# A change to a kernel

A Trainium2 kernel in raw Bass. Each change is traced through the code before it is run; then its result is given, and at the end why.

## The inputs

From the reference program:

~~~python
D_MODEL = 1024
BATCH = 1
SEQ = 256
DEPTH = 2
HEAD_DIM = 64
MOBA_HEADS = (D_MODEL // 2) // HEAD_DIM
MOBA_WIDTH = MOBA_HEADS * HEAD_DIM
DIFF_HEADS = (D_MODEL // 2) // (2 * HEAD_DIM)
DIFF_V_DIM = 2 * HEAD_DIM
DIFF_WIDTH = DIFF_HEADS * DIFF_V_DIM
MIX_WIDTH = MOBA_WIDTH + DIFF_WIDTH
IN_WIDTH = 3 * MOBA_WIDTH + 3 * DIFF_WIDTH
MOBA_BLOCK = 256
MOBA_TOPK = 3
MOBA_Q_CHUNK = 64
DENSE_Q_BLOCK = 128
ROPE_THETA = 500000.0
ROPE_DIM = HEAD_DIM // 4
D_FF = -(-(8 * D_MODEL) // (3 * 256)) * 256
N_MOD = 6
EPS = 1e-6
N_MEM = 256
D_MIX = D_MODEL
SB_HEADS = 8
SB_HEAD_DIM = (D_MIX // 2) // SB_HEADS
SB_WIDTH = SB_HEADS * SB_HEAD_DIM
SB_BLOCK = 128
RET_HEADS = 4
RET_HEAD_DIM = (D_MIX // 2) // RET_HEADS
RET_WIDTH = RET_HEADS * RET_HEAD_DIM
RET_CHUNK = 128
ROPE_BASE = 10000.0
IN_COLS = 3 * SB_WIDTH + 4 * RET_WIDTH
XA_HEADS = 4
XA_HEAD_DIM = D_MODEL // XA_HEADS
PEER_HEADS = 8
PEER_NKEYS = 128
PEER_N_EXPERTS = PEER_NKEYS * PEER_NKEYS
PEER_DQ = 256
def setup_inputs(seed=0):
    out = dict(first_inputs(seed))
    for name, value in second_inputs(seed + 1).items():
        if name != "x":
            out[name + "_2"] = value
    return out
def setup_inputs(seed=0):
    import zlib
    import numpy as np
    out = dict(_drawn_inputs(seed))
    spreads = {}
    factors = {'norm_mix': 3.203,
     'moba_q_norm': 5.181,
     'moba_k_norm': 5.237,
     'moba_out_norm': 3.075,
     'diff_q_norm': 4.977,
     'diff_k_norm': 4.772,
     'diff_subln': 3.96,
     'norm_ffn': 3.014,
     'mix_norm_2': 3.706,
     'sb_norm_2': 4.706,
     'ret_norm_2': 6.039,
     'xa_norm_2': 8.0,
     'mem_norm_2': 8.0,
     'peer_norm_2': 10.475,
     'final_norm_2': 31.993}
    for name, (base, spread) in spreads.items():
        noise = np.random.default_rng([zlib.crc32(name.encode()), seed]).standard_normal(out[name].shape)
        drawn = base * np.exp(spread * noise) if base else spread * noise
        out[name] = __import__('jax').numpy.asarray(drawn.astype(out[name].dtype))
    for name, factor in factors.items():
        out[name] = (out[name] * factor).astype(out[name].dtype)
    return out
~~~

## The kernel

This version passes the check below. Parts that the changes do not touch are left out, as marked.

~~~python
import math
from contextlib import ExitStack
import numpy as np
import concourse.bass as bass
from concourse import mybir
P = 128
F32 = mybir.dt.float32
F32R = mybir.dt.float32r
U32 = mybir.dt.uint32
BF16 = mybir.dt.bfloat16
F16 = mybir.dt.float16
I32 = mybir.dt.int32
# ... lines 13 to 16 left out
D = 1024
DEPTH = 2
# ... lines 19 to 32 left out
    def mark(self, key):
        self.n += self.by
        if not self.known:
            self.value[key] = self.n
        return self.sem, self.by
    def at(self, key):
        return self.sem, self.value[key] if self.known else 1
    def has(self, key):
        return key in self.value
class Counting:
    def step(self, *a, **k):
        return self
# ... lines 45 to 50 left out
    def wait_ge(self, sem, value):
        if self.past.get(sem, 0) < value:
            self.past[sem] = value
            self.e.wait_ge(sem, value)
# ... lines 55 to 59 left out
    def take(self, key, b):
        if b is None:
            b = 4 + self.turn % 4
            self.turn += 1
        before = self.held.get(b)
        self.held[b] = key
        self.where[key] = b
        return b, before
# ... lines 68 to 72 left out
    def step(self, k):
        done, self.made = self.made, list(range(self.n, min(32, self.n + k)))
        self.n += len(self.made)
        return done, self.made
def lists(a):
    def wunits(name, l, n):
        return [("w", a[name][l, i]) for i in range(n)]
    def munits(l, c):
        return [("m", a["wmod"][l, c, k], l, c, k) for k in range(8)]
# ... lines 82 to 87 left out
        return o + ms
# ... lines 89 to 95 stand in the diff
        return o
    units = []
    ffn = []
    for l in range(DEPTH):
        g = [(("w", a["wgate"][l, i]), ("w", a["wup"][l, i]), ("w", a["wdown"][l, i])) for i in range(11)]
        o = [g[0][0], g[0][1]]
# ... lines 102 to 109 stand in the diff
        units += [wunits("win2", l, 14)[i] for i in (0, 2, 1, 3, *range(4, 14))] + wunits("wout2", l, 4)
# ... lines 111 to 114 left out
def program(nc, a, out):
    ctx = ExitStack()
    signals = []
    def signal(name, by=1):
        s = Signal(ctx.enter_context(nc.semaphore(name)), by)
        signals.append(s)
        return s
    base = 16512
    arena = ctx.enter_context(nc.sbuf_tensor("arena", [P, (229344 - base) // 4], F32))
    def at(name, off, n, dt):
        return nc.alloc_sbuf_tensor_at(name, [P, n], dt, offset=base + off)
# ... lines 126 to 132 left out
    AG = at("big", 73728, 32768, F32)
    HIDH = at("hidh", 73728 + 4 * 30720, 1024, F32R)
    HIDL = at("hidl", 73728 + 4 * 31744, 1024, F32R)
    MTH = at("mth", 73728 + 4 * 28672, 2048, F32R)
    MTL = at("mtl", 73728 + 4 * 30720, 2048, F32R)
    SM = at("small", 204800, 2000, F32)
    IDNB = at("idnb", 204800 + 4 * 1888, 128, BF16)
    MASKB = at("maskb", 204800 + 4 * 1816, 128, BF16)
    IOTAH = at("iotah", 204800 + 4 * 1888, 128, F16)
    bank = [ctx.enter_context(nc.psum_tensor(f"bank{i}", [P, 512], F32)) for i in range(8)]
    banks = Banks()
    def psum(key):
        return bank[banks.where.get(key, 0)]
    def ag(o, n):
        return AG[:, o:o + n]
# ... lines 148 to 154 left out
                        for n, o in (("ti", 256), ("tj", 512), ("ghi", 768), ("glo", 1464)))
# ... lines 156 to 165 stand in the diff
    DG = [SM[:, 256:512], SM[:, 512:768]]
    MACC = ag(6144, 2048)
    GR = [ag(2048 + 2048 * l, 2048) for l in range(DEPTH)]
    SIDE = [ag(13312, UN), ag(15360, UN)]
    XA = ag(0, 2048)
    MEM = ag(19456, 2048)
# ... lines 172 to 177 left out
    XN = ag(9216, 2048)
    TMP = ag(11264, 2048)
    ROPE = ag(10496, 512)
    PRQ, PRV, QKT, PR, PTR, OO = 13312, 17408, 19456, 23552, 25088, 26624
    LAMB = ag(13312, 512)
    XN2 = ag(2048, 2048)
    CST, DT, TN = 6144, 7168, 8704
    SBQ, SBK, RQ, RK, RT = 8960, 9984, 11008, 12032, 13056
# ... lines 186 to 192 left out
    units = lists(a)
# ... lines 194 to 199 left out
    order_of = {u: (main, i, NRAW) for i, u in enumerate(main)}
# ... lines 201 to 207 stand in the diff
    first, n = {}, 0
    for name, count in stages:
        first[name] = n
# ... lines 211 to 218 left out
    before = {x: ends[y] for x, y in zip(chain[1:] + ["end"], chain)}
    jobs = {}
# ... lines 221 to 232 stand in the diff
    d_back = [signal(f"back{t}", 16) for t in range(2)]
    d_out = [signal(f"out{i}", 16) for i in range(4)]
    unit, hi_read, turned, scored, valued, modsum, gated = (signal(x) for x in (
        "pe_unit", "pe_hi_read", "pe_turned", "pe_scored", "pe_valued", "pe_modsum", "pe_gated"))
    hi, took_a, squared, part_hi, a_set, a_soft = (signal(x) for x in (
        "act_hi", "act_took", "act_squared", "act_part_hi", "act_setup", "act_soft"))
    lo, took_v, part_lo, mac, v_set, normal, v_soft, roped_v, top, hot = (signal(x) for x in (
        "dve_lo", "dve_took", "dve_part_lo", "dve_mod", "dve_setup", "dve_norm", "dve_soft", "dve_rope", "dve_top",
# ... lines 241 to 246 stand in the diff
        on.wait_ge(d_raw[slot[u][1]].sem, 16 * (i // n + 1))
    def fence(on, stage):
        on.wait_ge(*lo.at(min(before[stage] + 1, total - 1)))
        if stage == ("mix2", 0):
# ... lines 251 to 256 stand in the diff
            on.wait_ge(*(p_add if i < 2 else normal).at((*stage, "x", i)))
        else:
            on.wait_ge(*took_v.at(("y", *stage, i)))
# ... lines 260 to 277 left out
    def tensor(e, on):
        used = [0]
        def clear(key, b=None):
            b, held = banks.take(key, b)
            if took_a.has(held):
                on.wait_ge(*took_a.at(held))
            if took_v.has(held):
                on.wait_ge(*took_v.at(held))
            return b
# ... lines 287 to 308 stand in the diff
                modulation(*jobs[k], low)
            used[0] += 1
            on.wait_ge(*hi.at(k))
            return k
        def a_unit(key, H, L, ready, between=None, b=None):
# ... lines 314 to 330 left out
            for n in range(2):
                for q in range(8):
                    m = e.matmul(o[n], w[:, q, c[n]], H[:, q * 256:(q + 1) * 256], start=False, stop=q == 7,
# ... lines 334 to 340 stand in the diff
                    clear(keys[t], b[t])
            h, w = whi(k).rearrange("p (k n) -> p k n", k=4), wlo(k).rearrange("p (k n) -> p k n", k=4)
            for pair in range(2):
                ready(2 * half + pair)
                for t in range(2):
                    for q in (2 * pair, 2 * pair + 1):
                        o = (half * 4 + q) * 256 + t * 128
                        e.matmul(psum(keys[t])[:, :], H[:, o:o + 128], h[:, q, :], start=half == 0 and q == 0,
                                 stop=False, skip_group_check=True)
# ... lines 350 to 355 stand in the diff
                    o = (half * 4 + q) * 256 + t * 128
# ... lines 357 to 406 left out
        def turn_all(name, src, dg):
            on.wait_ge(*normal.at((*name, "diag")))
            for q in range(4):
# ... lines 410 to 415 stand in the diff
# ... lines 416 to 423 left out
# ... lines 424 to 431 stand in the diff
                        turn(("m", l), q, MEM, DG[1], q)
                if nb >= 3:
# ... lines 434 to 453 stand in the diff
# ... lines 454 to 460 left out
            def values(i):
# ... lines 462 to 471 left out
                e.matmul(bank[o + 1][:, c:c + d], pt[:, 256:384], v[1], start=False, stop=True).then_inc(
# ... lines 473 to 482 stand in the diff
                    values(i - 3)
                if i >= 14:
                    out_part(("o1", l), OO, i - 14)
            def fill(f):
                if f < 4:
# ... lines 488 to 501 stand in the diff
# ... lines 502 to 714 left out
                def between():
                    for g in due:
                        gate(0, g)
# ... lines 718 to 735 left out
    def scalar(e, on):
        at, used = [0], [0]
        def upto(k):
            while at[0] <= min(k, total - 1):
                j = at[0]
                at[0] += 1
                u = place_of[j]
                landed(on, u)
                if j >= NSP:
# ... lines 745 to 761 stand in the diff
            ss = ST[:, 16 * slot_:16 * slot_ + 4]
            for i in range(4):
                ready(i)
                if i >= 2:
                    on.wait_ge(*squared.at((*name, i - 2)))
                e.activation(junk[:, (i % 2) * 512:(i % 2 + 1) * 512], src[:, i * 512:(i + 1) * 512], ACT.Square,
                             scale=1.0 / 32, accum_out=ss[:, i:i + 1]).then_inc(*squared.mark((*name, i)))
        def turn_scaled(key, scale, H, free):
            on.wait_ge(*turned.at(key))
            free()
            for k in range(2):
                c = 2 * key[-1] + k
                e.activation(H[:, c * 256:(c + 1) * 256], psum(key)[:, k * 256:(k + 1) * 256], ACT.Copy,
# ... lines 775 to 788 stand in the diff
                        e.activation(TMP[:, c * 256:(c + 1) * 256], ps[:, k * 256:(k + 1) * 256], ACT.Identity,
                                     scale=scale[:, c:c + 1], bias=bias[:, c:c + 1]).then_inc(*took_a.mark((*name, q)))
# ... lines 791 to 795 left out
        def copy(dst, key, ready):
            ready()
            e.copy(dst, psum(key)[:, :]).then_inc(*took_a.mark(key))
# ... lines 799 to 812 left out
        last_h = [0]
        def first_mixer(l):
# ... lines 815 to 818 left out
            def query(n):
                for t in range(2):
# ... lines 821 to 825 left out
                    e.activation(dst, psum(key)[:, :].rearrange("p (c n) -> p c n", c=4), ACT.Copy,
# ... lines 827 to 839 stand in the diff
                    query(nb - 3)
# ... lines 841 to 866 left out
            def turn_weights(i):
                key = ("pt", l, i)
                on.wait_ge(*turned.at(key))
                if i >= 4:
# ... lines 871 to 876 stand in the diff
                if f >= 4:
                    key = ("K", l, f - 4)
                    e.copy(ag(PRQ + (f - 4) * 512, 512), psum(key)[:, :]).then_inc(*took_a.mark(key))
                    return
                for t in range(2):
                    key = ("V", l, f // 2, t)
                    e.copy(ag(PRQ + 2048 + t * 1024 + f // 2 * 512, 512), psum(key)[:, :]).then_inc(*took_a.mark(key))
# ... lines 884 to 909 stand in the diff
# ... lines 910 to 914 left out
        def feed_forward(l):
            name = ("ffn", l)
# ... lines 917 to 923 stand in the diff
                    upto(k + 2)
# ... lines 925 to 1059 left out
        def peer(l):
# ... lines 1061 to 1100 left out
                split_weights(v + 1)
# ... lines 1102 to 1113 stand in the diff
        for l in range(DEPTH):
# ... lines 1115 to 1118 left out
    def vector(e, on):
        at, used = [0], [0]
# ... lines 1121 to 1132 left out
        def modulate(u, l, c, k):
            r, co = slot[u][0], COND[:, k:k + 1]
            landed(on, u)
            if k == 0:
                on.wait_ge(*a_set.at("cond"))
# ... lines 1138 to 1144 stand in the diff
            e.scalar_tensor_tensor(MACC, r, co, MACC, ALU.mult, ALU.add).then_inc(*mac.mark((l, c, k)))
        made = set()
        def columns(l, c):
# ... lines 1148 to 1165 stand in the diff
            if k in jobs:
                columns(*jobs[k])
            upto(k + 1)
            return k
        def inverse(name, slot_):
            c = 16 * slot_
            on.wait_ge(*squared.at((*name, 3)))
            e.scalar_tensor_tensor(ST[:, c + 4:c + 6], ST[:, c:c + 4:2], EPS, ST[:, c + 1:c + 4:2], ALU.add,
                                   ALU.add).then_inc(*normal.mark((*name, "sum")))
        def diag(name, slot_, free):
            inverse(name, slot_)
            on.wait_ge(*inv.at(name))
            on.wait_ge(*d_const.at(0))
            free()
            for i in range(2):
                e.tensor_scalar(DG[slot_][:, i * 128:(i + 1) * 128], IDN, ST[:, 16 * slot_ + 6 + i:16 * slot_ + 7 + i],
                                None, ALU.mult).then_inc(*normal.mark((*name, "diag")))
        def rest(key, scale, H, L):
            ps = psum(key)
            on.wait_ge(*took_a.at(key))
            for k in range(2):
                c = 2 * key[-1] + k
                sl = slice(c * 256, (c + 1) * 256)
                e.scalar_tensor_tensor(L[:, sl], ps[:, k * 256:(k + 1) * 256], scale[:, c:c + 1], H[:, sl].bitcast(F32),
                                       ALU.mult, ALU.subtract).then_inc(*took_v.mark(key))
# ... lines 1191 to 1204 stand in the diff
                        e.tensor_scalar(TMP[:, c * 256:(c + 1) * 256], psum(key)[:, k * 256:(k + 1) * 256],
                                        scale[:, c:c + 1], bias[:, c:c + 1], ALU.mult, ALU.add).then_inc(
# ... lines 1207 to 1209 left out
        def add(stage, gate):
            late = []
            for i in range(4):
# ... lines 1213 to 1215 left out
                if gate is None:
# ... lines 1217 to 1223 stand in the diff
                xs = ag(1024 + (i % 2) * 512, 512)
                on.wait_ge(*took_v.at(("y", *stage, i)))
# ... lines 1226 to 1251 left out
                e.tensor_tensor(m3[:, :, 1], m3[:, :, 0], scale, ALU.mult).then_inc(*v_soft.mark((*key, "nb")))
            else:
                e.tensor_scalar(m3[:, :, 1], m3[:, :, 0], -scale, None, ALU.mult).then_inc(*v_soft.mark((*key, "nb")))
# ... lines 1255 to 1258 left out
        def first_mixer(l):
# ... lines 1260 to 1263 left out
                    fence(on, name)
# ... lines 1265 to 1271 stand in the diff
                q = ag(PRQ + n * 1024, 1024).rearrange("p (t n d) -> p t n d", t=2, n=8)
# ... lines 1273 to 1282 left out
                    e.tensor_scalar(QS[:, x:x + 16], rs, 0.125, None, ALU.mult).then_inc(*roped_v.mark((l, n, "scale")))
                    e.tensor_scalar(QN[:, x:x + 16], rs, -0.125, None, ALU.mult).then_inc(*roped_v.mark((l, n, "scale")))
# ... lines 1285 to 1297 left out
# ... lines 1298 to 1306 stand in the diff
                    rope(nb - 1)
# ... lines 1308 to 1334 left out
            def combine(i):
# ... lines 1336 to 1351 left out
                for j, (c0, c1) in enumerate(spans):
# ... lines 1353 to 1362 stand in the diff
                if i == 10:
# ... lines 1364 to 1367 left out
# ... lines 1368 to 1373 stand in the diff
                                        ri[:, :, t].unsqueeze(2).broadcast_to([P, 8, 64]), ALU.mult).then_inc(
# ... lines 1375 to 1389 left out
        def feed_forward(l):
            name = ("ffn", l)
# ... lines 1392 to 1398 stand in the diff
                    upto(k + 2)
# ... lines 1400 to 1584 left out
            e.tensor_scalar(u2, bp, 15, None, ALU.bitwise_and).then_inc(*top.mark((l, "col", t)))
# ... lines 1586 to 1766 left out
        def lambda_sums():
            lv = LAMB.rearrange("p (l a b d) -> p l a b d", l=2, a=2, b=2)
            on.wait_ge(*d_lam.at(0))
            for l in range(2):
                e.tensor_tensor(LP[:, l * 128:(l + 1) * 128].rearrange("p (a d) -> p a d", a=2), lv[:, l, :, 0],
                                lv[:, l, :, 1], ALU.mult).then_inc(*v_set.mark("lam products"))
            on.wait_ge(*v_set.at("lam products"))
            e.tensor_reduce(LS, LP.rearrange("p (a d) -> p a d", a=4), X, ALU.add).then_inc(*v_set.mark("lam"))
# ... lines 1775 to 1788 left out
        on.wait_ge(*d_c1.at(0))
        e.tensor_copy(MASKB[:, :], MASK).then_inc(*v_set.mark("masks"))
# ... lines 1791 to 1800 stand in the diff
# ... lines 1801 to 1811 left out
    def gpsimd(e, on):
        def inverse(name, slot_):
            c = 16 * slot_
            on.wait_ge(*v_set.at("ones"))
            on.wait_ge(*normal.at((*name, "sum")))
            e.tensor_tensor(ST[:, c + 6:c + 8], ST[:, c + 4:c + 6], NHALF[:, 0:2], ALU.pow).then_inc(*inv.mark(name))
# ... lines 1818 to 1821 left out
        def add(stage):
            for i in range(2):
                xs = ag(i * 512, 512)
                on.wait_ge(*took_v.at(("y", *stage, i)))
                e.tensor_tensor(xs, TMP[:, i * 512:(i + 1) * 512], xs, ALU.add).then_inc(*p_add.mark((*stage, "x", i)))
        def first_mixer(l):
# ... lines 1828 to 1835 stand in the diff
                    *inv.mark(("q", l, nb)))
# ... lines 1837 to 1874 left out
        def peer(l):
            inverse(("peer", l), 0)
            for t in range(2):
                for w in range(2):
                    on.wait_ge(*top.at((l, "pick", t, w)))
                    on.wait_ge(*top.at((l, "tif", t)))
                    for h in range(8):
# ... lines 1882 to 1887 stand in the diff
# ... lines 1888 to 1893 left out
    def sync(e, on):
        at, used = [0], [0]
        def fetch(order, i, n):
# ... lines 1897 to 1905 left out
            e.dma_start(slot[u][0], units[u][1]).then_inc(*d_raw[slot[u][1]].mark(u))
        def upto(k):
# ... lines 1908 to 1934 stand in the diff
# ... lines 1935 to 1940 left out
            for _ in range(33):
                upto(take() + 2)
# ... lines 1943 to 1948 stand in the diff
# ... lines 1949 to 1952 left out
        def peer(l):
# ... lines 1954 to 1967 left out
# ... lines 1968 to 1983 stand in the diff
# ... lines 1984 to 1996 left out
    count = Counting()
# ... lines 1998 to 2014 left out
    c1 = np.concatenate([mask, np.tile(inv, (P, 1))], 1)
# ... lines 2016 to 2025 left out
    c2 = np.concatenate([cos, cos, -sin, sin, *dec, tneg, -np.ones((P, P))], 1)
    return c0.astype(np.float32), c1.astype(np.float32), c2.astype(np.float32)
def lay_out(v):
    v = {k: np.asarray(x) for k, x in v.items()}
    L = DEPTH
    asc = np.ascontiguousarray
# ... lines 2032 to 2040 left out
    c0, c1, c2 = tables()
    w = v["w_in"].reshape(L, D, 6, 512)[:, :, [0, 1, 3, 4, 2, 5]].reshape(L, D, 3072)
    w2 = v["w_in_2"]
    def halves(x):
        return x.reshape(L, D, 2, 2, 2, 64).transpose(0, 1, 2, 4, 3, 5).reshape(L, D, 512)
# ... lines 2046 to 2048 left out
    wkv = np.concatenate([a_form(v["xa_wkv_2"][:, :, 0:D]), b_form(v["xa_wkv_2"][:, :, D:2 * D])], 1)
    def col(x):
        return x.reshape(-1, P).T
    cols = []
    for l in range(L):
        cols += [col(v["norm_mix"][l]), col(v["norm_ffn"][l]),
                 col(np.concatenate([np.tile(v["moba_out_norm"][l], 8), np.tile(v["diff_subln"][l], 4)])),
                 col(v["mix_norm_2"][l]), col(np.concatenate([v["sb_norm_2"][l], v["ret_norm_2"][l]])),
# ... lines 2057 to 2063 stand in the diff
                                                               "diff_k_norm")])
    return {
        "const0": c0, "const1": c1, "const2": c2,
# ... lines 2067 to 2073 stand in the diff
        "wq": a_form(v["xa_wq_2"]), "wo": c_form(v["xa_wo_2"]), "pwq": a_form(v["peer_wq_2"]),
# ... lines 2075 to 2089 left out
~~~

## The check

Each version is built for the chip and then run in the instruction-level simulator with its race detector on. The run must end, and the outputs must be finite and agree with the reference within bounds. A version can fail by a data race, a semaphore race, a deadlock, NaN or inf, wrong values, a read of memory that it has not written, or a refusal by the build. The simulator fills memory that was never written with NaN and refuses most reads of bytes that still belong to an earlier tile.

## Change 1, to the kernel above

~~~diff
--- before.py
+++ after.py
@@ -89,7 +89,7 @@
     def first_mixer(l, after, ms):
         kv = wunits("wkv", l, 8)
         o = []
-        for i, w in enumerate(wunits("win", l, 12) + kv[4:] + kv[:4] + wunits("wout", l, 4)):
+        for i, w in enumerate(wunits("win", l, 12) + kv[4:] + (kv[:4] if l else []) + wunits("wout", l, 4)):
             o.append(w)
             for _ in range(after.count(i)):
                 o.append(ms.pop(0))
@@ -102,8 +102,9 @@
         for i in range(1, 11):
             o += [g[i][0], g[i][1], g[i - 1][2]]
         ffn.append(o + [g[10][2]])
-    units += munits(0, 0)
-    units += first_mixer(0, [2, 4, 6, 8, 9, 10, 11, 12, 15, 15, 16, 16, 17, 18, 19, 20], munits(0, 1) + munits(0, 2))
+    m0, k0 = munits(0, 0), wunits("wkv", 0, 8)
+    units += [m0[0], m0[1], k0[0], m0[2], k0[1], m0[3], m0[4], k0[2], m0[5], m0[6], m0[7], k0[3]]
+    units += first_mixer(0, [0, 2, 4, 6, 8, 9, 10, 11, 13, 13, 14, 14, 15, 15, 16, 17], munits(0, 1) + munits(0, 2))
     units += ffn[0][0:1] + spread(ffn[0][1:], munits(1, 0) + munits(1, 1))
     units += first_mixer(1, [2, 5, 8, 11, 13, 15, 17, 19], munits(1, 2)) + ffn[1]
     for l in range(DEPTH):
@@ -156,10 +157,10 @@
     COLS = SM[:, 1024:1152]
     CC = SM[:, 1152:1160]
     COND = SM[:, 1160:1168]
-    MODC = SM[:, 1168:1232]
-    GQ = SM[:, 1232:1240]
+    MODC = SM[:, 1168:1264]
+    GQ = SM[:, 1264:1272]
     NLAM = SM[:, 1952:1954]
-    ONES = SM[:, 1240:1368]
+    ONES = SM[:, 1272:1274]
     NHALF = SM[:, 1368:1400]
     ST = SM[:, 1400:1880]
     QS, QN = ST[:, 224:256], ST[:, 256:288]
@@ -201,7 +202,8 @@
     order_of.update({u: (side, i, 2) for i, u in enumerate(side)})
     stages = []
     for l in range(DEPTH):
-        stages += [(("win", l), 12), (("kv", l), 8), (("wout", l), 4), (("ffn", l), 33)]
+        stages += [] if l else [(("mem", 0), 4)]
+        stages += [(("win", l), 12), (("kv", l), 8 if l else 4), (("wout", l), 4), (("ffn", l), 33)]
     for l in range(DEPTH):
         stages += [(("win2", l), 14), (("wout2", l), 4)]
         stages += [(("wq", l), 4), (("wo", l), 4), (("pwq", l), 8), (("pu", l), 64), (("pv", l), 64)]
@@ -221,12 +223,13 @@
     for u, x in enumerate(units):
         if x[0] == "m" and x[4] == 7 and x[2:4] != (0, 0):
             jobs[sum(p < u for p in place_of) + 1] = x[2:4]
-    sums = {0: [(0, 0), (1, 1)], 1: [(1, 2)], 2: [(0, 3)]}
-    d_const, d_cols, d_c1, d_pos, d_rowg, d_lam, d_brow, d_gfin = (
-        signal(f"in_{x}", 16) for x in ("const", "cols", "c1", "pos", "rowg", "lam", "brow", "gfin"))
+    d_const, d_cols, d_c1, d_pos, d_rowg, d_lam, d_gfin = (
+        signal(f"in_{x}", 16) for x in ("const", "cols", "c1", "pos", "rowg", "lam", "gfin"))
+    d_gout, d_gate = signal("gate_out", 16), signal("gate_in", 16)
     d_x = [signal(f"in_x{t}", 16) for t in range(2)]
     d_mem = [signal(f"in_mem{t}", 16) for t in range(2)]
     d_raw = [signal(f"in_raw{i}", 16) for i in range(NRAW + 2)]
+    d_kout = signal("k_out", 16)
     d_kvout = [signal(f"kv_out{l}", 16) for l in range(DEPTH)]
     d_kv, d_k2, d_keys = signal("kv_in", 16), signal("in_const2", 16), signal("in_keys", 16)
     d_spill = [signal(f"spill{t}", 16) for t in range(2)]
@@ -241,6 +244,7 @@
         "dve_hot"))
     inv, p_add, p_keep, p_mul = (signal(x) for x in ("pool_inverse", "pool_add", "pool_keep", "pool_mul"))
     kv_scratch = [nc.dram_tensor(f"kvs{l}", [P, 4096], F32, kind="Internal").ap() for l in range(DEPTH)]
+    gate_rows = nc.dram_tensor("gs", [2 * DEPTH, D], F32, kind="Internal").ap()
     scratch = nc.dram_tensor("xs", [2 * P, D], F32, kind="Internal").ap()
     def landed(on, u):
         _, i, n = order_of[u]
@@ -251,6 +255,13 @@
             on.wait_ge(*d_kvout[1].at(1))
     def normed(on, name, q):
         on.wait_ge(*(part_lo if name[0] in ("mix1", "ffn") else took_v).at((*name, q)))
+    def shifts(l, c):
+        o = l * 48 + (0 if c == 0 else 24)
+        return MODC[:, o:o + 8], MODC[:, o + 8:o + 16]
+    def moved(on, l, c):
+        if c:
+            on.wait_ge(*took_v.at(("mc", l, 1)))
+        on.wait_ge(*took_v.at(("mc", l, c)))
     prior = dict(zip(chain[1:], chain))
     def added(on, stage, i):
         if stage[0] in ("mix1", "ffn"):
@@ -287,22 +298,10 @@
         def modulation(l, c, low):
             on.wait_ge(*mac.at((l, c, 7)))
             on.wait_ge(*v_set.at("ones"))
-            for half, what in sums[c]:
-                b = clear(("mc", l, what), half if low else None)
-                for q in range(8):
-                    m = e.matmul(bank[b][:, q:q + 1], MACC[:, half * 1024 + q * 128:half * 1024 + (q + 1) * 128],
-                                 ONES[:, 0:1], start=True, stop=True)
-                m.then_inc(*modsum.mark((l, what)))
-            if c:
-                half = 0 if c == 1 else 1
-                on.wait_ge(*d_brow.at((l, c)))
-                for q in range(2):
-                    b = clear(("mg", l, c - 1, q), 2 + q if low else None)
-                    x = (c - 1) * 1024 + q * 512
-                    e.matmul(bank[b][:, :], ONES, MACC[:, half * 1024 + q * 512:half * 1024 + (q + 1) * 512],
-                             start=True, stop=False)
-                    e.matmul(bank[b][:, :], ONES[0:1, :], GR[l][0:1, x:x + 512], start=False, stop=True).then_inc(
-                        *modsum.mark((l, "g", c - 1, q)))
+            b = clear(("mc", l, c), 0 if low else None)
+            for q in range(16):
+                m = e.matmul(bank[b][:, q:q + 1], MACC[:, q * 128:(q + 1) * 128], ONES[:, 0:1], start=True, stop=True)
+            m.then_inc(*modsum.mark((l, c)))
         def take(low=False):
             k = used[0]
             if k in jobs:
@@ -334,7 +333,7 @@
                                  skip_group_check=True)
             m.then_inc(*unit.mark(k))
             return k
-        def b_unit(keys, H, L, half, ready, low=False, b=(None, None)):
+        def b_unit(keys, H, L, half, ready, low=False, b=(None, None), between=None):
             k = take(low)
             if half == 0:
                 for t in range(2):
@@ -350,6 +349,8 @@
                         m = e.matmul(psum(keys[t])[:, :], L[:, o:o + 128], h[:, q, :], start=False, stop=False,
                                      skip_group_check=True)
             m.then_inc(*hi_read.mark(k))
+            if between is not None:
+                between()
             on.wait_ge(*lo.at(k))
             for t in range(2):
                 for q in range(4):
@@ -410,6 +411,10 @@
                 turn(name, q, src, dg)
         def first_mixer(l):
             name = ("mix1", l)
+            if l == 0:
+                turn_all(("m", 0), MEM, DG[1])
+                for i in range(4):
+                    a_unit(("K", 0, i), MTH, MTL, lambda q: normed(on, ("m", 0), q))
             turn_all(name, XA, DG[0])
             if l == 0:
                 modulation(0, 0, True)
@@ -424,8 +429,7 @@
             for nb in range(6):
                 keys = [("q", l, nb, t) for t in range(2)]
                 b_unit(keys, HTH, HTL, 0, lambda q: normed(on, name, q), True)
-                if nb == 2:
-                    on.wait_ge(*normal.at(("m", 0, "diag")))
+                if l and nb == 2:
                     for t in range(2):
                         on.wait_ge(*d_mem[t].at(l))
                     for q in range(4):
@@ -434,20 +438,23 @@
                     turn_query(nb - 3)
                 b_unit(keys, HTH, HTL, 1, lambda q: normed(on, name, q), True)
             turn_query(3)
-            def scores(nq, h):
-                b = clear(("s", l, nq, h))
+            def scores(nq, hs):
+                of = [bank[clear(("s", l, nq, h))] for h in hs]
                 on.wait_ge(*took_a.at(("qt", l, nq, 1)))
                 on.wait_ge(*took_a.at(("qt", l, nq + 1, 1)))
                 on.wait_ge(*v_set.at("masks"))
-                p0, c = 64 * (h % 2), h // 2
-                q = [AG[p0:p0 + 64, QKT + nq * 1024 + c * 256 + t * 128:][:, 0:128] for t in range(2)]
-                k = AG[p0:p0 + 64, QKT + (nq + 1) * 1024 + c * 256:][:, 0:256]
-                e.matmul(bank[b][:, 0:128], q[0], k[:, 0:128], start=True, stop=False)
-                e.matmul(bank[b][:, 0:128], IDNB[:, :], MASKB[:, :], start=False, stop=True)
-                e.matmul(bank[b][:, 128:256], q[1], k[:, 0:128], start=True, stop=True)
-                e.matmul(bank[b][:, 256:384], q[1], k[:, 128:256], start=True, stop=False)
-                e.matmul(bank[b][:, 256:384], IDNB[:, :], MASKB[:, :], start=False, stop=True).then_inc(
-                    *scored.mark(("s", l, nq, h)))
+                def rows(n, h, first, count):
+                    return AG[64 * (h % 2):64 * (h % 2) + 64, QKT + n * 1024 + h // 2 * 256 + first:][:, 0:count]
+                for o, h in zip(of, hs):
+                    e.matmul(o[:, 0:128], rows(nq, h, 0, 128), rows(nq + 1, h, 0, 128), start=True, stop=False,
+                             skip_group_check=True)
+                for o, h in zip(of, hs):
+                    e.matmul(o[:, 128:384], rows(nq, h, 128, 128), rows(nq + 1, h, 0, 256), start=True, stop=False,
+                             skip_group_check=True)
+                for o, h in zip(of, hs):
+                    e.matmul(o[:, :].rearrange("p (a n) -> p a n", a=2)[:, :, 0:128], IDNB[:, :],
+                             MASKB[:, :].unsqueeze(1).broadcast_to([P, 2, 128]), start=False, stop=True,
+                             skip_group_check=True).then_inc(*scored.mark(("s", l, nq, h)))
             def turn_weights(i):
                 b = clear(("pt", l, i))
                 if i < 8:
@@ -473,10 +480,9 @@
                     *valued.mark(("o", l, i)))
             def step(i):
                 if i < 8:
-                    scores(0, i)
+                    scores(0, (i,))
                 elif i < 12:
-                    scores(2, 2 * (i - 8))
-                    scores(2, 2 * (i - 8) + 1)
+                    scores(2, (2 * (i - 8), 2 * (i - 8) + 1))
                 if 2 <= i < 14:
                     turn_weights(i - 2)
                 if 3 <= i < 15:
@@ -488,14 +494,19 @@
                     def ready(q):
                         normed(on, ("m", l), q)
                         if q % 2:
-                            step(2 * f)
-                    b_unit([("V", l, f // 2, t) for t in range(2)], MTH, MTL, f % 2, ready, b=(2, 3))
+                            step(f * n)
+                    b_unit([("V", l, f // 2, t) for t in range(2)], MTH, MTL, f % 2, ready, b=(2, 3),
+                           between=None if l else lambda: step(f * n + 1))
                 else:
-                    a_unit(("K", l, f - 4), MTH, MTL, lambda q: normed(on, ("m", l), q), lambda: step(2 * f),
+                    a_unit(("K", l, f - 4), MTH, MTL, lambda q: normed(on, ("m", l), q), lambda: step(f * n),
                            (2, 3, 0, 1)[f - 4])
-                step(2 * f + 1)
-            for f in range(8):
+                if (f + 1) * n < 12 or l:
+                    step((f + 1) * n - 1)
+            n = 2 if l else 3
+            for f in range(8 if l else 4):
                 fill(f)
+            for i in range(16 if l else 11, 16):
+                step(i)
             project(("o1", l), ("mix1", l), OO)
         def out_part(name, o, q):
             on.wait_ge(*normal.at((*name, "scaled", q // 2)))
@@ -745,17 +756,9 @@
                     on.wait_ge(*hi_read.at(j - NSP))
                     on.wait_ge(*lo.at(j - NSP))
                 e.activation(whi(j), slot[u][0], ACT.Copy).then_inc(*hi.mark(j))
-        def gates(l, c):
-            for q in range(2 if c else 0):
-                key = ("mg", l, c - 1, q)
-                on.wait_ge(*modsum.at((l, "g", c - 1, q)))
-                e.copy(GR[l][:, (c - 1) * 1024 + q * 512:(c - 1) * 1024 + (q + 1) * 512],
-                       psum(key)[:, :]).then_inc(*took_a.mark(key))
         def take():
             k = used[0]
             used[0] += 1
-            if k in jobs:
-                gates(*jobs[k])
             upto(k + 1)
             return k
         def squares(name, slot_, src, junk, ready):
@@ -775,14 +778,13 @@
                              scale=scale[:, c:c + 1]).then_inc(*took_a.mark(key))
         def split(dst, src, key):
             e.activation(dst, src, ACT.Copy).then_inc(*part_hi.mark(key))
-        def turn_moved(name, l, what, free):
-            scale, bias = MODC[:, l * 32 + what * 8:l * 32 + what * 8 + 8], MODC[:, l * 32 + what * 8 - 8:l * 32 + what * 8]
+        def turn_moved(name, l, c2, free):
+            bias, scale = shifts(l, c2)
             for q in range(4):
                 if q % 2:
                     ps = psum((*name, q))
                     on.wait_ge(*turned.at((*name, q)))
-                    on.wait_ge(*took_v.at(("mc", l, what - 1)))
-                    on.wait_ge(*took_v.at(("mc", l, what)))
+                    moved(on, l, c2)
                     free()
                     for k in range(2):
                         c = 2 * q + k
@@ -827,13 +829,10 @@
                                  scale=GQ[:, l * 4 + n:l * 4 + n + 1]).then_inc(*took_a.mark(key))
             if l:
                 squares(name, 0, XA, XN[:, 0:1024], lambda i: (since(), added(on, prior[name], i)))
-            turn_moved(name, l, 1, lambda: l and on.wait_ge(*unit.at(last_h[0])))
+            turn_moved(name, l, 0, lambda: l and on.wait_ge(*unit.at(last_h[0])))
             for nb in range(6):
                 take()
-                if l == 0 and nb == 1:
-                    squares(("m", 0), 1, MEM, ag(9216, 1024), lambda i: (
-                        on.wait_ge(*squared.at(("mix1", 0, 3))), on.wait_ge(*d_mem[i // 2].at(0))))
-                if nb == 2:
+                if l and nb == 2:
                     for q in range(4):
                         turn_scaled(("m", l, q), COLS[:, l * 64 + 48:l * 64 + 56], MTH, since)
                 if nb >= 3:
@@ -871,6 +870,7 @@
                     on.wait_ge(*valued.at(("o", l, i - 4)))
                 since()
                 e.copy(ag(PTR + (i % 4) * 384, 384), psum(key)[:, 0:384]).then_inc(*took_a.mark(key))
+            n = 2 if l else 3
             def filled(f):
                 on.wait_ge(*unit.at(first["kv", l] + f))
                 on.wait_ge(*turned.at(("qt", l, 3, 1)))
@@ -884,26 +884,28 @@
             os = [ag(OO + t * 1024, 1024) for t in range(2)]
             for i in range(16):
                 if i == 11:
-                    filled(5)
+                    filled(5 if l else 3)
                 if i < 12:
                     score(i)
-                if i % 2 == 0:
+                if i % n == 0 and i // n < (8 if l else 4):
                     take()
                 if 2 <= i < 14:
                     turn_weights(i - 2)
-                if i in (3, 7, 9, 13):
-                    filled(i // 2)
+                if i in ((3, 7, 9, 13) if l else (5,)):
+                    filled(i // n)
                 if i == 10:
                     head_squares(("o1", l, 0), [o[:, 0:512] for o in os], [TMP[:, 0:512], TMP[:, 512:1024]],
                                  lambda t: on.wait_ge(*took_v.at(("o", l, t))))
                 if i >= 14:
                     out_parts(("o1", l), l, (i - 14,))
-            filled(7)
+            if l:
+                filled(7)
             upto(used[0] + 1)
             for t in range(2):
                 key = ("o", l, 2 + t)
                 on.wait_ge(*valued.at(("o", l, 11)))
                 since()
+                on.wait_ge(*d_kout.at(0))
                 e.copy(os[t][:, 512:1024], psum(key)[:, :]).then_inc(*took_a.mark(key))
             head_squares(("o1", l, 1), [o[:, 512:1024] for o in os], [TMP[:, 1024:1536], TMP[:, 1536:2048]],
                          lambda t: on.wait_ge(*took_a.at(("o", l, 2 + t))))
@@ -917,7 +919,7 @@
             def since():
                 fence(on, name)
             squares(name, 0, XA, XN[:, 0:1024], lambda i: (since(), added(on, prior[name], i)))
-            turn_moved(name, l, 3, lambda: on.wait_ge(*unit.at(last_h[0])))
+            turn_moved(name, l, 2, lambda: on.wait_ge(*unit.at(last_h[0])))
             def down(i):
                 k = take()
                 if i < 10:
@@ -1102,12 +1104,21 @@
             last_h[0] = k
         on.wait_ge(*d_cols.at(0))
         e.activation(COND, CC, ACT.Silu).then_inc(*a_set.mark("cond"))
-        squares(("mix1", 0), 0, XA, XN[:, 0:1024], lambda i: on.wait_ge(*d_x[i // 2].at(0)))
+        squares(("m", 0), 1, MEM, ag(10240, 1024), lambda i: on.wait_ge(*d_mem[i // 2].at(0)))
         on.wait_ge(*v_set.at("angle"))
         e.activation(ag(8992, 32), ag(8928, 32), ACT.Sin).then_inc(*a_set.mark("sin"))
         on.wait_ge(*v_set.at("lam"))
         e.activation(ST[:, 32:36], ST[:, 32:36], ACT.Exp).then_inc(*a_set.mark("lam"))
         upto(0)
+        for q in range(4):
+            turn_scaled(("m", 0, q), COLS[:, 48:56], MTH, lambda: on.wait_ge(*d_cols.at(0)))
+        for i in range(4):
+            k = take()
+            key = ("K", 0, i)
+            on.wait_ge(*unit.at(k))
+            e.copy(ag(OO + i * 512, 512), psum(key)[:, :]).then_inc(*took_a.mark(key))
+            if i == 1:
+                squares(("mix1", 0), 0, XA, XN[:, 0:1024], lambda i: on.wait_ge(*d_x[i // 2].at(0)))
         for l in range(DEPTH):
             first_mixer(l)
             feed_forward(l)
@@ -1138,7 +1149,6 @@
                 prev = {(0, 0): None, (0, 1): (0, 0), (0, 2): (0, 1), (1, 0): (0, 2), (1, 1): (1, 0), (1, 2): (1, 1)}[l, c]
                 if prev is not None:
                     columns(*prev)
-                    on.wait_ge(*modsum.at((prev[0], "g", prev[1] - 1, 1) if prev[1] else (prev[0], 1)))
                 e.tensor_scalar(MACC, r, co, None, ALU.mult).then_inc(*mac.mark((l, c, k)))
                 return
             on.wait_ge(*mac.at((l, c, k - 1)))
@@ -1148,18 +1158,16 @@
             if (l, c) in made:
                 return
             made.add((l, c))
-            for half, what in sums[c]:
-                key = ("mc", l, what)
-                dst = MODC[:, l * 32 + what * 8:l * 32 + what * 8 + 8]
-                on.wait_ge(*modsum.at((l, what)))
-                on.wait_ge(*d_cols.at(0))
-                if what in (0, 2):
-                    e.tensor_tensor(dst, psum(key)[:, 0:8], dst, ALU.add).then_inc(*took_v.mark(key))
-                else:
-                    g = COLS[:, l * 64 + (0 if what == 1 else 8):][:, 0:8]
-                    e.tensor_tensor(dst, psum(key)[:, 0:8], dst, ALU.add).then_inc(*normal.mark(key))
-                    on.wait_ge(*normal.at(key))
-                    e.scalar_tensor_tensor(dst, dst, 1.0, g, ALU.add, ALU.mult).then_inc(*took_v.mark(key))
+            key = ("mc", l, c)
+            dst = MODC[:, l * 48 + c * 16:l * 48 + c * 16 + 16]
+            on.wait_ge(*modsum.at((l, c)))
+            on.wait_ge(*d_cols.at(0))
+            e.tensor_tensor(dst, psum(key)[:, 0:16], dst, ALU.add).then_inc(*took_v.mark(key))
+            if c != 1:
+                g = COLS[:, l * 64 + 4 * c:l * 64 + 4 * c + 8]
+                scale = shifts(l, c)[1]
+                on.wait_ge(*took_v.at(key))
+                e.scalar_tensor_tensor(scale, scale, 1.0, g, ALU.add, ALU.mult).then_inc(*took_v.mark(key))
         def take():
             k = used[0]
             used[0] += 1
@@ -1191,14 +1199,13 @@
         def split(dst, src, high, key):
             on.wait_ge(*part_hi.at(key))
             e.tensor_tensor(dst, src, high.bitcast(F32), ALU.subtract).then_inc(*part_lo.mark(key))
-        def turn_moved(name, l, what, free):
-            scale, bias = MODC[:, l * 32 + what * 8:l * 32 + what * 8 + 8], MODC[:, l * 32 + what * 8 - 8:l * 32 + what * 8]
+        def turn_moved(name, l, c2, free):
+            bias, scale = shifts(l, c2)
             for q in range(4):
                 key = (*name, q)
                 if q % 2 == 0:
                     on.wait_ge(*turned.at(key))
-                    on.wait_ge(*took_v.at(("mc", l, what - 1)))
-                    on.wait_ge(*took_v.at(("mc", l, what)))
+                    moved(on, l, c2)
                     free()
                     for k in range(2):
                         c = 2 * q + k
@@ -1217,7 +1224,7 @@
                     e.tensor_tensor(xs, psum(key)[:, :], xs, ALU.add).then_inc(*took_v.mark(key))
                     continue
                 l, c, g = gate
-                on.wait_ge(*took_a.at(("mg", l, c, 1)))
+                on.wait_ge(*d_gate.at((l, c)))
                 e.tensor_tensor(TMP[:, i * 512:(i + 1) * 512], psum(key)[:, :], g[:, (i % 2) * 512:(i % 2 + 1) * 512],
                                 ALU.mult).then_inc(*took_v.mark(key))
             for i in (2, 3) if gate is not None else ():
@@ -1265,7 +1272,7 @@
             if l:
                 diag(name, 0, since)
             columns(l, 0)
-            turn_moved(name, l, 1, lambda: None)
+            turn_moved(name, l, 0, lambda: None)
             def rope(n):
                 c = 40 + 32 * (n % 2)
                 rs = ST[:, c + 16:c + 32]
@@ -1298,9 +1305,7 @@
                 e.tensor_tensor(q[:, :, :, 0:16], ra, rb, ALU.add).then_inc(*roped_v.mark((l, n, "rope")))
             for nb in range(6):
                 take()
-                if l == 0 and nb == 1:
-                    diag(("m", 0), 1, lambda: None)
-                if nb == 3:
+                if l and nb == 3:
                     for q in range(4):
                         rest(("m", l, q), COLS[:, l * 64 + 48:l * 64 + 56], MTH, MTL)
                 if 1 <= nb <= 4:
@@ -1353,10 +1358,11 @@
                     e.scalar_tensor_tensor(p[:, c0:c1], p[:, c0:c1], ri[:, 0, j:j + 1], p2[:, c0:c1], ALU.mult,
                                            ALU.add).then_inc(*v_soft.mark(("w", l, i)))
             os = [ag(OO + t * 1024, 1024) for t in range(2)]
+            n = 2 if l else 3
             for i in range(16):
                 if i < 12:
                     score(i)
-                if i % 2 == 0:
+                if i % n == 0 and i // n < (8 if l else 4):
                     take()
                 if 9 <= i <= 12:
                     combine(i - 1)
@@ -1368,6 +1374,7 @@
                     on.wait_ge(*v_soft.at(("ri", l)))
                     on.wait_ge(*valued.at(("o", l, 7)))
                     since()
+                    on.wait_ge(*d_kout.at(0))
                     for t in range(2):
                         key = ("o", l, t)
                         e.tensor_tensor(v8(os[t][:, 0:512]), v8(psum(key)[:, :]),
@@ -1392,7 +1399,7 @@
             def since():
                 fence(on, name)
             diag(name, 0, since)
-            turn_moved(name, l, 3, lambda: None)
+            turn_moved(name, l, 2, lambda: None)
             def down(i):
                 k = take()
                 if i < 10:
@@ -1791,10 +1798,17 @@
         on.wait_ge(*d_const.at(0))
         e.tensor_copy(IDNB[:, :], IDN).then_inc(*v_set.mark("masks"))
         angles()
+        lambda_sums()
+        diag(("m", 0), 1, lambda: None)
+        upto(0)
+        for q in range(4):
+            rest(("m", 0, q), COLS[:, 48:56], MTH, MTL)
+        take()
+        take()
+        rotations()
+        take()
         diag(("mix1", 0), 0, lambda: None)
-        lambda_sums()
-        rotations()
-        upto(0)
+        take()
         lambdas()
         for l in range(DEPTH):
             first_mixer(l)
@@ -1828,8 +1842,6 @@
             if l:
                 inverse(("mix1", l), 0)
             for nb in range(4):
-                if l == 0 and nb == 1:
-                    inverse(("m", 0), 1)
                 c = 40 + 32 * (nb % 2)
                 on.wait_ge(*normal.at(("q", l, nb)))
                 e.tensor_tensor(ST[:, c + 16:c + 32], ST[:, c:c + 16], NHALF[:, 0:16], ALU.pow).then_inc(
@@ -1882,6 +1894,7 @@
                         eh = ag((E1, E2)[w] + h * 256, 256).rearrange("p (k a) -> p k a", k=16)
                         tf = ag(TIF + t * 256 + (2 * h + w) * 16, 16).unsqueeze(1).broadcast_to([P, 16, 16])
                         e.tensor_tensor(eh, eh, tf, ALU.mult).then_inc(*p_mul.mark((l, "pick", t, w)))
+        inverse(("m", 0), 1)
         inverse(("mix1", 0), 0)
         for l in range(DEPTH):
             first_mixer(l)
@@ -1908,27 +1921,47 @@
             while at[0] < len(units) and (k >= total or at[0] <= place_of[k]):
                 u = at[0]
                 at[0] += 1
-                if units[u][0] == "m" and units[u][4] == 0 and units[u][3]:
-                    l, c = units[u][2:4]
-                    e.dma_start(GR[l][0:1, (c - 1) * 1024:c * 1024], a["bgate"][l, c - 1]).then_inc(*d_brow.mark((l, c)))
                 order, i, n = order_of[u]
                 fetch(order, i + n, n)
+        def gate_out(l, c):
+            g = l * 48 + (16 if c == 1 else 40)
+            on.wait_ge(*took_v.at(("mc", l, c)))
+            e.dma_start(gate_rows[2 * l + c - 1].rearrange("(q p) -> p q", p=P), MODC[:, g:g + 8],
+                        allow_slow_non_contiguous=True).then_inc(
+                *d_gout.mark((l, c)))
+        def gate_in(l, c):
+            on.wait_ge(*d_gout.at((l, c)))
+            e.dma_start(GR[l][:, (c - 1) * 1024:c * 1024], gate_rows[2 * l + c - 1].partition_broadcast(P)).then_inc(
+                *d_gate.mark((l, c - 1)))
         def take():
             k = used[0]
             used[0] += 1
             upto(k + 1)
+            if k - 1 in jobs and jobs[k - 1][1]:
+                gate_out(*jobs[k - 1])
+            if k - 3 in jobs and jobs[k - 3][1]:
+                gate_in(*jobs[k - 3])
             return k
         def halves(dst, src, done, key):
             for t in range(2):
                 e.dma_start(dst[:, t * 1024:(t + 1) * 1024], src[t * P:(t + 1) * P, :]).then_inc(*done[t].mark(key))
         def first_mixer(l):
-            for _ in range(20):
+            if l == 0:
+                for _ in range(4):
+                    take()
+                on.wait_ge(*took_a.at(("K", 0, 3)))
+                e.dma_start(kv_scratch[0][:, 0:2048], ag(OO, 2048)).then_inc(*d_kout.mark(0))
+            for _ in range(20 if l else 16):
                 take()
             upto(used[0] + 1)
             for _ in range(2):
                 take()
-            on.wait_ge(*took_a.at(("K", l, 3)))
-            e.dma_start(kv_scratch[l], ag(PRQ, 4096)).then_inc(*d_kvout[l].mark(l))
+            if l:
+                on.wait_ge(*took_a.at(("K", l, 3)))
+                e.dma_start(kv_scratch[l], ag(PRQ, 4096)).then_inc(*d_kvout[l].mark(l))
+            else:
+                on.wait_ge(*took_a.at(("V", l, 1, 1)))
+                e.dma_start(kv_scratch[l][:, 2048:4096], ag(PRQ + 2048, 2048)).then_inc(*d_kvout[l].mark(l))
             for _ in range(2):
                 take()
         def feed_forward(l):
@@ -1943,6 +1976,7 @@
         def second_mixer(l):
             fence(on, ("mix2", l))
             e.dma_start(ag(CST, 2816), a["const2"]).then_inc(*d_k2.mark(l))
+            on.wait_ge(*d_kout.at(0))
             on.wait_ge(*d_kvout[l].at(l))
             e.dma_start(ag(KT, 4096), kv_scratch[l]).then_inc(*d_kv.mark(l))
             for _ in range(14):
@@ -1968,16 +2002,16 @@
             for _ in range(57):
                 take()
         e.dma_start(SM[:, 0:256], a["const0"]).then_inc(*d_const.mark(0))
-        e.dma_start(SM[:, 1024:1240], a["cols"]).then_inc(*d_cols.mark(0))
+        e.dma_start(SM[:, 1024:1272], a["cols"]).then_inc(*d_cols.mark(0))
         e.dma_start(ag(8768, 136), a["const1"]).then_inc(*d_c1.mark(0))
         e.dma_start(POSI.bitcast(I32), a["pos"]).then_inc(*d_pos.mark(0))
-        halves(XA, a["x"], d_x, 0)
+        halves(MEM, a["mem"], d_mem, 0)
         for i in range(NRAW):
             fetch(main, i, NRAW)
+        e.dma_start(LAMB, a["lam"].partition_broadcast(P)).then_inc(*d_lam.mark(0))
         e.dma_start(ROWG, a["rowg"].partition_broadcast(P)).then_inc(*d_rowg.mark(0))
-        e.dma_start(LAMB, a["lam"].partition_broadcast(P)).then_inc(*d_lam.mark(0))
         upto(0)
-        halves(MEM, a["mem"], d_mem, 0)
+        halves(XA, a["x"], d_x, 0)
         for l in range(DEPTH):
             first_mixer(l)
             feed_forward(l)
@@ -2057,7 +2091,7 @@
                  col(v["xa_norm_2"][l]), col(v["mem_norm_2"][l]), col(v["peer_norm_2"][l])]
     bias = v["b_mod"].reshape(L, 6, 1024)
     cols += [col(v["c"].reshape(-1)), np.zeros((P, 8), np.float32)]
-    cols += [col(bias[l, i]) for l in range(L) for i in (0, 1, 3, 4)]
+    cols += [col(bias[l, i]) for l in range(L) for i in range(6)]
     cols += [np.tile(np.concatenate([np.ones(16, np.float32), v[n][l][16:]]), 2)[:, None] for l in range(L)
              for n in ("moba_q_norm", "moba_k_norm", "diff_q_norm", "diff_k_norm")]
     rowg = np.concatenate([v[n][l] for l in range(L) for n in ("moba_q_norm", "moba_k_norm", "diff_q_norm",
@@ -2067,7 +2101,6 @@
         "cols": asc(np.concatenate(cols, 1)), "rowg": rowg,
         "lam": asc(v["diff_lambda"].reshape(-1)),
         "x": asc(v["x"][0]), "mem": asc(v["mem_2"][0]), "pos": asc(v["positions"][0].reshape(2, P).T),
-        "bgate": asc(bias[:, [2, 5]].reshape(L, 2, 1, 1024)),
         "wmod": asc(v["w_mod"].reshape(L, 8, P, 3, UN).transpose(0, 3, 1, 2, 4)),
         "win": b_form(w), "wout": c_form(v["w_out"]), "wgate": a_form(v["w_gate"]), "wup": a_form(v["w_up"]),
         "wdown": c_form(v["w_down"]), "win2": win2, "wout2": c_form(v["w_out_2"]), "wkv": wkv,
~~~

### Trace

1. The diff, hunk by hunk.
 - Unit lists: memory units `k0[0..3]` lead, interleaved with `munits(0, 0)`; the layer 0 kv tail shrinks to 4 and the `after` list is new.
 - SM map: `MODC` becomes 96 columns, `GQ` moves to 1264, `ONES` becomes 1272:1274.
 - Stages: `("mem", 0)` of 4 is added; layer 0 kv has 4.
 - Signals: `d_brow` and `sums` go; `d_gout`, `d_gate`, `d_kout` come. DRAM `gate_rows` is new, with helpers `shifts` and `moved`.
 - Tensor: `modulation` is 16 matmuls into one bank; `b_unit` gains `between`; mem K units come first; `scores` takes head pairs; `step` is re-paced.
 - Scalar: `gates` is removed, `turn_moved` re-indexed, the K prologue added.
 - Vector: `columns` is rewritten on the single key `("mc", l, c)`; the prologue is reordered; `add` waits on `d_gate`.
 - GpSimd: `inverse(("m", 0), 1)` moves first.
 - Sync: `gate_out`, `gate_in`, a split kv store, reordered loads.
 - Host: `cols` gets 6 bias groups; `bgate` is dropped.

2. Do the SM columns add up? `cols` is 128 norm columns + 8 for c + 8 zeros + 2·6·8 = 96 + 8 = 248. The DMA fills 1024:1272, also 248. `MODC` is 1168:1264, `GQ` 1264:1272, `ONES` 1272:1274, clear of `NHALF` at 1368. They agree.

3. Do the modulation indices agree? For l = 0, `shifts(0, 0)` gives 0:8 (shift) and 8:16 (scale). `shifts(0, 2)` has o = 24, giving 24:32 and 32:40. Chunk c fills c·16 to c·16+16, so c = 1 holds gate 1 and shift 2, and c = 2 holds scale 2 and gate 2. `gate_out` takes 16 or 40, the two gate columns. The norm weight offset `4 * c` gives 0 and 8, as before. All correct.

4. Is the unit numbering consistent? Units 0-3 are memory, 4-15 win, 16-19 kv, 20-23 wout. The (0, 1) eighth unit follows win 11, so `jobs` gets 16 + 1 = 17; the (0, 2) eighth follows list index 17, so 22 + 1 = 23. Chunk (0, 0) is excluded and handled by `modulation(0, 0, True)`. Its last unit `m0[7]` stands before `k0[3]`, so the vector engine has accumulated it by `upto(3)`. Unit (0, 1, 0) stands between win 0 and win 1 and is met in `upto(5)`, from the take after `columns(0, 0)`. The MACC handover holds: `columns` waits for `modsum` of the chunk before MACC is rewritten.

5. Prologue order: does TensorE wait for anything VectorE issues behind its own wait? TensorE turns MEM after the ("m", 0) diag, issued by VectorE before its first take; then 4 `a_unit`s need `normed` ("m", 0), from `rest` on VectorE. It then turns XA after diag ("mix1", 0), issued before VectorE's fourth take. Each producer precedes the consumer's need. `modulation(0, 0, True)` waits `mac` (0, 0, 7), which VectorE reaches through `upto`. It then marks `modsum` (0, 0), and nothing blocks so far.

6. Prologue memory: junk for the MEM squares is 10240:11264, overlapping `ROPE` at 10496. `rotations()` runs after `diag(("m", 0), ...)`, whose `inverse` waits `squared` ("m", 0, 3). K copies land in 26624:28672, below `MTH` at 28672. This closes.

7. How do wait values arise? `mark` does `self.n += self.by` and, `if not self.known`, `self.value[key] = self.n`. `at` returns `self.value[key] if self.known else 1`. The counting pass fills `value`; a key marked several times keeps the count of its last mark. The emitting pass reads that last count for every `at`, wherever the call stands. `rest`, for example, marks one key twice and its readers want the second.

8. The rewritten `columns` for (0, 0). First comes `e.tensor_tensor(dst, psum(key)[:, 0:16], dst, ALU.add).then_inc(*took_v.mark(key))`. Since `c != 1`, next is `on.wait_ge(*took_v.at(key))`, then `e.scalar_tensor_tensor(scale, ...).then_inc(*took_v.mark(key))`. Both instructions mark the same key on the same signal. The removed form marked the add on `normal` and waited on `normal.at(key)`, with only the final instruction on `took_v`.

9. Numbers. Let `took_v` stand at V before the add. In the counting pass the add sets `value[("mc", 0, 0)]` = V+1 and the second instruction overwrites it with V+2. In the emitted program the add raises the semaphore to V+1, and the wait asks for V+2.

10. Can anything else supply that increment? `took_v` is one of VectorE's signals; its marks in the printed code sit on vector instructions. Every later vector instruction is behind this wait, the intended second increment included.

11. Could `wait_ge` drop the wait? It skips only where `self.past.get(sem, 0)` is already at least the value. An earlier VectorE wait for V+2 on its own signal would itself have blocked, so the wait is emitted.

12. Could the value still be V+1? Only if `known` were false while emitting; then `at` would return 1 everywhere and no forward wait would carry its real count. `count = Counting()` stands where both passes are driven; the driving lines are left out, but ScalarE waits such as `moved` rely on counts marked later in program text. For c = 1 the branch is skipped and one mark remains, so that case is sound; c = 0 and c = 2 hit the fault.

13. Who is stuck behind it? VectorE never issues the scale fix or its half of `turn_moved`. ScalarE's `turn_moved` waits at q = 0 on `took_v` for ("mix1", 0, 0), which VectorE marks only behind its own wait. TensorE waits in `clear` for VectorE to take ("mix1", 0, 0) from its bank, and sync stops when slots are no longer freed. The stop is total and independent of timing.

14. Remaining places, briefly. The 512-column score bank splits as 0:128, 128:384, then the mask at 0:128 and 256:384, in issue order on TensorE; the Trainium skill's PSUM page has matmul writes landing in issue order. The second matmul's start clears the bank's bits, not its data, and the mask then meets a cleared bit at 0:128. By the skill's PSUM rule a matmul without the flag overwrites where the bit is clear, so 0:128 would lose its scores if `start=True` is the clearing flag. In the old code the masked group closed before the next start, so this is a possible value fault, but it lies beyond the stop. The gate store and reload are ordered by `d_gout`.

15. Weighing: the VectorE wait for its own not yet issued second mark is met on every schedule, in layer 0 before the first win unit's data is ready. The score bank question comes later and is less settled. The forecast is a hang.

Verdict before the run: it deadlocks (chance of passing: 3 in 100).

### Result

The version deadlocked.

~~~text
DeadlockException: Deadlock detected!
simulate(): machine quiescent with 35 timeline(s) still parked — deadlock:
  core 0 I-117: parked on SemWait { wait: SyncWait { sync_type: semaphore, id: 148, ant_name: Some("dve_mod"), wait_mode: sem_ge_imm, wait_value: Some(9), wait_reg: None }, receive_overhead_ns: 0 }
  core 0 I-1184: parked on SemWait { wait: SyncWait { sync_type: semaphore, id: 146, ant_name: Some("dve_took"), wait_mode: sem_ge_imm, wait_value: Some(12), wait_reg: None }, receive_overhead_ns: 8 }
  core 0 I-4624: parked on SemWait { wait: SyncWait { sync_type: semaphore, id: 146, ant_name: Some("dve_took"), wait_mode: sem_ge_imm, wait_value: Some(10), wait_reg: None }, receive_overhead_ns: 7 }
[cut]
~~~

## Trying a fix

Steps 8 to 11 found it: `rest` leaves `dve_took` at 8, the add in `columns(0, 0)` makes 9, and its own wait wants 10, as I-4624's line shows. Layer 1 and chunk 2 share it. Step 14's second clearing flag in `scores` is also mended. The message is cut.

~~~diff
--- before.py
+++ after.py
@@ -450,5 +450,5 @@
                              skip_group_check=True)
                 for o, h in zip(of, hs):
-                    e.matmul(o[:, 128:384], rows(nq, h, 128, 128), rows(nq + 1, h, 0, 256), start=True, stop=False,
+                    e.matmul(o[:, 128:384], rows(nq, h, 128, 128), rows(nq + 1, h, 0, 256), start=False, stop=False,
                              skip_group_check=True)
                 for o, h in zip(of, hs):
@@ -1163,9 +1163,9 @@
             on.wait_ge(*modsum.at((l, c)))
             on.wait_ge(*d_cols.at(0))
-            e.tensor_tensor(dst, psum(key)[:, 0:16], dst, ALU.add).then_inc(*took_v.mark(key))
+            e.tensor_tensor(dst, psum(key)[:, 0:16], dst, ALU.add).then_inc(*(took_v if c == 1 else normal).mark(key))
             if c != 1:
                 g = COLS[:, l * 64 + 4 * c:l * 64 + 4 * c + 8]
                 scale = shifts(l, c)[1]
-                on.wait_ge(*took_v.at(key))
+                on.wait_ge(*normal.at(key))
                 e.scalar_tensor_tensor(scale, scale, 1.0, g, ALU.add, ALU.mult).then_inc(*took_v.mark(key))
         def take():
~~~

The add now signals `normal`, so VectorE's wait names an increment already issued, and `took_v` marks the finished columns only. In `scores` the first matmul clears the whole bank, columns 128:384 are then overwritten, and the mask adds to both blocks. The main risk is a fault in the re-paced steps or the gate reload, which no run has yet reached; left-out placements keep the forecast moderate. Chance of passing: 70 in 100.

The patched version passed the check.

The pass confirms that the deadlock is gone and that no second fault remains under this check; the patched version was not run on a chip. The two `columns` edits cure the wait for every `c != 1` in both layers. The `start=False` edit keeps the merged score and mask matmuls. It was not tested alone, so the run does not prove that it was needed. Nothing of the change is given up.

## Why change 1 failed

The rule that decides the case comes from the code of `mark` and `at`: a key marked twice is waited for at its last count. Before the change the add marked `normal`, so the wait in between named a count already issued. A chip would hang as well: the only increment that could meet the wait stands behind it in VectorE's own stream, and the Trainium skill's page on debugging hangs lists unsatisfiable semaphore waits as a cause.

The trace in hindsight. The forecast of a hang was right, and steps 8 to 11 decided it by the real cause.

Step 12 rested on left-out driving lines. The printed wait value of 10, not 1, settles that doubt. Step 10 covered only the printed marks, and the deadlock bears it out.

Step 14 raised a second fault: the second score matmul's `start=True` clears the bank's bits, so the mask overwrites columns 0:128. The failing run stopped in the deadlock, and no run had that line with the wait mended, so the wrong values were not seen. In the patched version that matmul is `start=False`, and its columns are overwritten because the first start cleared their bits. The skill's PSUM page supports the reading.

To carry over. When a change moves two marks onto one key of one signal, check whether a wait between them reads the last count, which the same engine can reach only after that wait. When matmul groups in one bank are interleaved, check which `start=True` clears bits that a later accumulation needs.
